# A change to a kernel

A Trainium2 kernel in Tile. Each change is traced through the code before it is run; then its result is given, and at the end why.

## The inputs

From the reference program:

~~~python
D_MODEL = 2048
BATCH = 1
SEQ = 512
DEPTH = 1
HEAD_DIM = 128
N_HEADS_A = 8
N_HEADS_B = 8
D_A = N_HEADS_A * HEAD_DIM
D_B = N_HEADS_B * HEAD_DIM
D_MIX = D_A + D_B
Q_RANK = 512
IDX_HEADS = 16
IDX_DIM = 64
TOPK_MAX = 256
N_BUCKETS = 32
MAX_DISTANCE = 128
Q_BLOCK = 128
N_GROUPS = 4
EXPERTS_PER_GROUP = 8
N_EXPERTS = N_GROUPS * EXPERTS_PER_GROUP
EXPERT_TOPK = 2
D_EXPERT = 512
MOE_BLOCK = 128
N_MOD = 6
EPS = 1e-6
IN_COLS = (Q_RANK, HEAD_DIM, HEAD_DIM, IDX_DIM, IDX_HEADS, D_B, D_B, D_B)
D_IN = sum(IN_COLS)
kernel_name = "hymba_dsa_stickbreak_hmoe_layer"
_drawn_inputs = setup_inputs
def setup_inputs(seed: int = 0) -> dict:
    key = jax.random.key(seed)
    ks = jax.random.split(key, 24)
    f = jnp.float32
    nrm = lambda k, shape, s: jax.random.normal(k, shape, f) * s
    L, D = DEPTH, D_MODEL
    return {
        "x": nrm(ks[0], (BATCH, SEQ, D), 1.0),
        "c": nrm(ks[1], (BATCH, D), 1.0),
        "w_mod": nrm(ks[2], (L, D, N_MOD * D), 0.5 * D ** -0.5),
        "b_mod": nrm(ks[3], (L, N_MOD * D), 0.02),
        "ln1_g": 1.0 + nrm(ks[4], (L, D), 0.02),
        "w_in": nrm(ks[5], (L, D, D_IN), D ** -0.5),
        "q_norm_g": 1.0 + nrm(ks[6], (L, Q_RANK), 0.02),
        "w_q_up": nrm(ks[7], (L, Q_RANK, D_A + IDX_HEADS * IDX_DIM), Q_RANK ** -0.5),
        "q_gain": 1.0 + nrm(ks[8], (L, HEAD_DIM), 0.02),
        "k_gain": 1.0 + nrm(ks[9], (L, HEAD_DIM), 0.02),
        "rel_bias": nrm(ks[10], (N_BUCKETS, N_HEADS_A), 0.5),
        "gn_a": 1.0 + nrm(ks[11], (L, D_A), 0.02),
        "gn_b": 1.0 + nrm(ks[12], (L, D_B), 0.02),
        "w_out": nrm(ks[13], (L, D_MIX, D), D_MIX ** -0.5),
        "ln2_g": 1.0 + nrm(ks[14], (L, D), 0.02),
        "router_g": nrm(ks[15], (L, D, N_GROUPS), D ** -0.5),
        "router_e": nrm(ks[16], (L, D, N_EXPERTS), D ** -0.5),
        "w_gate": nrm(ks[17], (L, N_EXPERTS, D, D_EXPERT), D ** -0.5),
        "w_up": nrm(ks[18], (L, N_EXPERTS, D, D_EXPERT), D ** -0.5),
        "w_down": nrm(ks[19], (L, N_EXPERTS, D_EXPERT, D), D_EXPERT ** -0.5),
    }
def setup_inputs(seed=0):
    import zlib
    import numpy as np
    out = dict(_drawn_inputs(seed))
    spreads = {}
    factors = {'ln1_g': 4.006,
     'q_norm_g': 4.74,
     'q_gain': 8.0,
     'k_gain': 8.0,
     'gn_a': 8.0,
     'gn_b': 7.873,
     'ln2_g': 4.507}
    for name, (base, spread) in spreads.items():
        noise = np.random.default_rng([zlib.crc32(name.encode()), seed]).standard_normal(out[name].shape)
        drawn = base * np.exp(spread * noise) if base else spread * noise
        out[name] = __import__('jax').numpy.asarray(drawn.astype(out[name].dtype))
    for name, factor in factors.items():
        out[name] = (out[name] * factor).astype(out[name].dtype)
    return out
~~~

## The kernel

This version passes the check below. Parts that the changes do not touch are left out, as marked.

~~~python
import math
from contextlib import ExitStack
import numpy as np
import concourse.bass as bass
import concourse.tile as tile
from concourse import mybir
from concourse.bass import ds
from concourse._compat import with_exitstack
F32 = mybir.dt.float32
F32R = mybir.dt.float32r
BF = mybir.dt.bfloat16
I32 = mybir.dt.int32
AF = mybir.ActivationFunctionType
OP = mybir.AluOpType
AX = mybir.AxisListType
PSUM = bass.MemoryType.PSUM
P = 128
S = 512
D = 2048
HD = 128
NA = 848
NE = 32
EPS = 1e-6
NEG = -1e30
SEL = -3e38
CAP = 64
V_SC1, V_SH1, V_SC2, V_SH2, V_LN1, V_LN2, V_C = (16 * i for i in range(7))
V_QN, V_QG, V_KG, V_GA, V_GB = 112, 116, 117, 118, 126
NV = 134
C_ID, C_US, C_CM, C_SK, C_EI, C_D8, C_D4, C_K, C_T = 0, 128, 256, 384, 400, 432, 440, 444, 508
NC_ = 516
AWAY = 4096
ORDER = ("B0", "B4", "Q2", "Q3", "Q0", "Q1", "B1", "B3", "B5")
SEGS = ("B0 B4 Q2 Q3", "Q0 Q1 B1", "B3", "B5", "O0 O1", "O2 O3 O4 O5")
MODS = (5, 7, 4, 11, 4, 30)
RATES = (1.2, 1.4, 1.1, 1.5, 0.6, 0.95, 0.2, 0.8, 0.65)
ROOM = (3, 3, 4)
PRE = 3
FAR = ("B0",)
SHARE = 6
CUT = (1280, 1280, 1536, 768)
class Lanes:
    def __init__(self, n):
        self.q, self.owed, self.k = [[] for _ in range(n)], 0.0, 0
    def add(self, lane, *gs):
        self.q[lane] += gs
    def tick(self, n=1.0):
        self.owed += n * len(self.q)
        while self.owed >= 1:
            self.owed -= 1
            q = self.q[self.k]
            self.k = (self.k + 1) % len(self.q)
            if q and next(q[0], StopIteration) is StopIteration:
                q.pop(0)
    def until(self, cond):
        while not cond():
            self.tick()
    def drain(self):
        self.until(lambda: not any(self.q))
@with_exitstack
def tile_hybrid_layer(ctx: ExitStack, tc, A, out, dbg=None):
# ... lines 62 to 65 left out
    sm = ctx.enter_context(tc.tile_pool(name="sm", bufs=1))
    big = ctx.enter_context(tc.tile_pool(name="big", bufs=23))
    ps = ctx.enter_context(tc.tile_pool(name="ps", bufs=4, space=PSUM))
    ctx.enter_context(tc.manual_schedule())
    def slot(shape, dt=F32, name="b"):
        t = big.tile(shape, dt, name=name, tag="b")
        return t
    def bank(tag, name, dt=F32):
        t = ps.tile([P, 512], dt, name=name, tag=tag)
        return t
    V, G, T, SC, Q = nc.vector, nc.gpsimd, nc.tensor, nc.scalar, nc.sync
    def act(o, i, f=AF.Copy, **kw):
        return SC.activation(o, i, f, **kw)
    def mm(o, l, r, start, stop, skip=False):
        return T.matmul(o, l, r, start=start, stop=stop, skip_group_check=skip)
    def debug(name, ap):
        if dbg is not None and name in dbg:
            G.dma_start(dbg[name], ap)
    def k2(shape, name, dt=F32):
        t = sm.tile(shape, dt, name=name, tag="k2", bufs=4)
        return t
    vecs = sm.tile([P, NV], F32, name="vecs")
    cst = sm.tile([P, NC_], F32, name="cst")
    ohd = k2([32, 384], "ohd")
    relb = sm.tile([32, 8], F32, name="relb")
    Q.dma_start(vecs, A["vecs"])
    xt = []
    def load_x(c):
        t = slot([P, 4, S], name=f"xt{c}")
        for e in range(2):
            Q.dma_start(t[:, 2 * e:2 * e + 2], xT.rearrange("(c e p j) t -> c e p j t", c=4, e=2, j=2)[c, e])
        xt.append(t)
# ... lines 98 to 101 left out
    one1 = sm.tile([P, 1], F32, name="one1")
    V.memset(one1, 1.0)
    mone1 = sm.tile([P, 1], F32, name="mone1")
    V.memset(mone1, -1.0)
    ones, mones = (t.to_broadcast([P, P]) for t in (one1, mone1))
    eps = sm.tile([P, 1], F32, name="eps")
    V.memset(eps, EPS)
    negU = sm.tile([P, P], F32, name="negU")
    cmask = cst[:, C_CM:C_CM + 128]
    ustrict = cst[:, C_US:C_US + 128]
    identb = sm.tile([P, P], BF, name="identb")
    smaskb = sm.tile([P, P], BF, name="smaskb")
    nc.scalar.preload_act_table_set("natural_log_exp_and_others")
    sil = sm.tile([P, 16], F32, name="sil")
# ... lines 116 to 119 left out
    def rstd(o, i, n):
        act(o, i, AF.Ln, scale=1.0 / n, bias=eps)
        act(o, o, AF.Exp, scale=-0.5)
        t = sm.tile(list(o.shape), F32, name="rt", tag="tmp", bufs=3)
        V.scalar_tensor_tensor(t, i, n * EPS, o, op0=OP.add, op1=OP.mult)
        V.scalar_tensor_tensor(t, t, 1.0 / n, o, op0=OP.mult, op1=OP.mult)
        V.tensor_scalar(t, t, -0.5, 1.5, op0=OP.mult, op1=OP.add)
        V.tensor_tensor(o, o, t, op=OP.mult)
# ... lines 128 to 136 left out
    CUTS = {SC2: CUT[0], SH2: CUT[1], G1: CUT[2], G2: CUT[3]}
    BCOL = 848
# ... lines 139 to 164 left out
    PIECES = tuple((256 * d, 256, 8) for d in range(8))
    items = []
    def halves(w):
        return [w] if w[0] == "A" else [w + (0,), w + (1,)]
# ... lines 169 to 177 left out
    def spread(ws, n):
        ws = [p for w in ws for p in halves(w)]
        for k, w in enumerate(ws):
            items.append(w)
            for _ in range(n * (k + 1) // len(ws) - n * k // len(ws)):
                items.append(later.pop(0))
    work = {n: [("B", int(n[1]), c) for c in range(4)] if n[0] == "B" else [("Q", int(n[1]))] for n in ORDER}
    OSEG = ((0, 0, 2), (1, 0, 2), (0, 2, 4), (1, 2, 4), (2, 0, 4), (3, 0, 4))
    work.update({f"O{k}": [("O", c, q) for q in range(a, b)] for k, (c, a, b) in enumerate(OSEG)})
    seg = [sum((work[n] for n in names.split()), []) for names in SEGS]
    for ws, n in zip(seg, MODS):
        spread(ws, n)
    n_phase1 = len(items)
    for n in range(NE // 2):
        items += [(k, 2 * n + r, c) for k in "gud" for c in range(4) for r in range(2)]
    raw, begun, n_loaded = {}, set(), 0
    def load_to(n):
        nonlocal n_loaded
        while n_loaded < min(n, len(items)):
            it = items[n_loaded]
            n_loaded += 1
            if it[0] in "BQO":
                it = it[:-1]
                if it in begun:
                    continue
                begun.add(it)
            ap, shape = src(it)
            t = slot(shape, name="w_" + "_".join(map(str, it)))
            if it[0] == "B":
                for e in range(2):
                    Q.dma_start(t[:, e], ap[:, e])
            else:
                Q.dma_start(t, ap)
            raw[it] = t
    deferred = []
    def later_run():
        for d in deferred:
            d[0] -= 1
        while deferred and deferred[0][0] <= 0:
            deferred.pop(0)[1]()
    modc = sm.tile([P, 64], F32, name="modc")
    a1, sh1, a2, sh2 = (modc[:, 16 * i:16 * i + 16] for i in range(4))
    accs, rowv = {}, {}
    def gemv(acc, w, s, cut, first):
        lo, hi = slice(0, cut), slice(cut, acc.shape[-1])
        if first:
            V.tensor_scalar(acc[:, lo], w[:, lo], s, None, op0=OP.mult)
            act(acc[:, hi], w[:, hi], AF.Identity, scale=s)
        else:
            V.scalar_tensor_tensor(acc[:, lo], w[:, lo], s, acc[:, lo], op0=OP.mult, op1=OP.add)
            act(w[:, hi], w[:, hi], AF.Identity, scale=s)
            G.tensor_tensor(acc[:, hi], acc[:, hi], w[:, hi], op=OP.add)
    def mod_chunk(v, c, q, lag):
        w = raw.pop(("m", v, c, q))
        if c is None:
            if q == 0:
                accs[v] = slot([P, D], name=f"accv{v}")
                if v in (G1, G2):
                    G.memset(accs[v], 0.0)
                    G.dma_start(accs[v][0:1], A["b_gate"][int(v == G2):int(v == G2) + 1])
            gemv(accs[v], w, sil[:, q:q + 1], CUTS[v], q == 0 and v not in (G1, G2))
            if q == 15:
                for b in range(4):
# ... lines 241 to 243 left out
        if q == 0:
            accs[v, c] = k2([P, n], f"acc{v}{c}") if v == SH1 and c else bank("at", f"md{v}{c}")
        acc = accs[v, c]
        for i in range(r):
            s = sil[:, r * q + i:r * q + i + 1]
            if v == SC1 or c == 0:
                k = 32 * (i % 4)
                mm(acc[k:k + 32, :n], s.to_broadcast([P, 32]), w[:, i], q == 0 and i < 4, r * q + i >= 12, True)
            else:
                gemv(acc, w[:, i], s, n * SHARE // 16, q == 0 and i == 0)
    def first_cols(c):
        o, n, _ = PIECES[c]
        return n // 256, slice(o // 128, (o + n) // 128)
    def turned(v, c):
        pb = accs.pop((v, c))
        e, k = first_cols(c)
        row = sm.tile([P, 256 * e], F32, name="row", tag="tmp", bufs=3)
# ... lines 261 to 272 left out
    def sh1_done(c):
        pb, acc = bank("at", f"sh1{c}"), accs.pop((SH1, c))
        e, k = first_cols(c)
        l = acc.rearrange("p (m q j) -> p m j q", m=e, j=2)
        for m in range(e):
            for j in range(2):
                for q in range(4):
                    qs = slice(32 * q, 32 * q + 32)
                    mm(pb[qs, 2 * m + j:2 * m + j + 1], l[:, m, j, qs], one1, True, True)
        V.tensor_tensor(sh1[:, k], pb[:, :2 * e], vecs[:, V_SH1 + k.start:V_SH1 + k.stop], op=OP.add)
# ... lines 283 to 301 left out
    def split(src_t, shape, name):
        h, l = slot(shape, F32R, name=name + "H"), slot(shape, F32R, name=name + "L")
        act(h, src_t)
        V.tensor_tensor(l, src_t, h.bitcast(F32), op=OP.subtract)
        return h, l
    def make_h(c, j):
        if j == 0:
            hH.append(slot([P, 4, S], F32R, name=f"h{c}H"))
            hL.append(slot([P, 4, S], F32R, name=f"h{c}L"))
        k = 4 * c + j
        t, h = xt[c][:, j], hH[c][:, j]
        act(t, t, AF.Identity, scale=a1[:, k:k + 1], bias=sh1[:, k:k + 1])
        act(h, t)
        V.tensor_tensor(hL[c][:, j], t, h.bitcast(F32), op=OP.subtract)
        if j == 3:
            debug(f"hH{c}", hH[c].bitcast(F32))
            debug(f"hL{c}", hL[c].bitcast(F32))
    HL, low_eng = {}, [V]
    def w_chunk(it):
        if it[0] == "A":
            HL[it] = split(raw.pop(it), [P, 2, NA], "wa")
            return
        h = it[-1]
        w = raw.pop(it[:-1]) if h else raw[it[:-1]]
        t = slot([P, 2, 2, 512], F32R, name="hl")
        s = w[:, h] if it[0] == "B" else w[:, 2 * h:2 * h + 2]
        act(t[:, 0], s)
        low_eng[0].tensor_tensor(t[:, 1], s, t[:, 0].bitcast(F32), op=OP.subtract)
        HL[it] = (t[:, 0], t[:, 1])
    AHEAD, LAG = 3, 2
    n_done = 0
    def advance(it, lag):
        nonlocal n_done
        target = it if isinstance(it, int) else items.index(it)
        while n_done <= target:
            load_to(n_done + 1 + AHEAD)
            cur = items[n_done]
            n_done += 1
            if cur[0] == "m":
                mod_chunk(*cur[1:], lag)
            else:
                w_chunk(cur)
        load_to(n_done + AHEAD)
    rb = sm.tile([P, S], F32, name="rb", tag="rb", bufs=2)
    pss = bank("at", "xss")
    for c in range(4):
        load_x(c)
    AHEAD = 6
    load_to(6)
    for c in range(4):
        sq = slot([P, 4, S], name=f"xsq{c}")
        act(sq, xt[c], AF.Square)
        sr = sm.tile([P, S], F32, name="sqr", tag="tmp", bufs=3)
# ... lines 355 to 357 left out
    def times_rb(c, js, eng):
        for j in js:
            eng.tensor_tensor(xt[c][:, j], xt[c][:, j], rb, op=OP.mult)
# ... lines 361 to 366 left out
    b31 = sm.tile([8, 1], F32, name="b31")
# ... lines 368 to 372 left out
    dram = ctx.enter_context(tc.tile_pool(name="dram", bufs=1, space=bass.MemoryType.DRAM))
    bd = dram.tile([8, 384], F32, name="bd")
# ... lines 375 to 395 left out
    def three(o, l, r, first, last):
        mm(o, l[0], r[0], first, False, True)
        mm(o, l[0], r[1], False, False, True)
        mm(o, l[1], r[0], False, last, True)
    def add_to(o, pb, first):
        if first:
            act(o, pb)
        else:
            V.tensor_tensor(o, o, pb, op=OP.add)
    def piece(d):
# ... lines 406 to 409 left out
        A, B = ({e: HL.pop(k + (e,)) for e in es} for k in (("A", c), ("B", 2, c)))
        first, last = d == 0, d == len(PIECES) - 1
        def w(W, j, cs):
            return [t[:, j % 2, cs] for t in W[j // 2]]
        def h(j, ts=slice(0, S)):
            return hH[c][:, j, ts], hL[c][:, j, ts]
        for j in js:
            for n in range(4):
                three(cq_ps[n], w(A, j, slice(128 * n, 128 * n + 128)), h(j), first and j == 0, last and j == 3)
            yield
        if last:
# ... lines 421 to 428 left out
        for i in range(2):
            pb = bank("at", "nat")
            for t in range(2):
                for j in js:
                    three(pb[:, 208 * t:208 * t + 208], h(j, slice(256 * i + 128 * t, 256 * i + 128 * t + 128)),
                          w(A, j, slice(640, 848)), j == js[0] and t == 0, j == js[-1])
            add_to(nat[:, 2 * i:2 * i + 2], pb[:, :416].rearrange("p (t n) -> p t n", t=2), first)
            yield
# ... lines 437 to 442 left out
    def prepare(d):
        o, n, r = PIECES[d]
        es = [(o // 512, o % 512 // 256 + e) for e in range(n // 256)]
        for v in (SH1, SC1):
# ... lines 447 to 449 left out
            for q in range(16 // r):
                advance(("m", v, d, q), 0)
                if (v, q) != (SC1, 16 // r - 1):
                    yield
            if d == 0 and v == SH1:
                for _ in turned(SH1, 0):
                    pass
# ... lines 457 to 469 left out
    def first_main():
        for it in early:
            advance(it, 0)
            yield
        yield from range(3 - PRE)
        for h in range(2):
            advance((ORDER[0][0], int(ORDER[0][1]), 0, h), 0)
            yield
# ... lines 478 to 488 left out
    AHEAD = 3
    ksq = sm.tile([P, S], F32, name="ksq", tag="tmp", bufs=3)
    act(ksq, kp, AF.Square)
    cqH, cqL = [], []
    def chain_a():
# ... lines 494 to 501 left out
        kd = sm.tile([P, 4, 2, 64], F32, name="kd", tag="tmp", bufs=3)
# ... lines 503 to 505 left out
        rc = sm.tile([P, S], F32, name="rc", tag="rb", bufs=2)
        rk = sm.tile([P, S], F32, name="rk", tag="rb", bufs=2)
# ... lines 508 to 519 left out
        kq = sm.tile([P, 1], F32, name="kq")
# ... lines 521 to 534 left out
    rq = sm.tile([P, 2, 4, 4], F32, name="rq")
    qb_done, kb_done, vb_done = [False, False], [True, False], [False, False]
    mbanks = {}
    def main_b(n, c, h):
        wH, wL = HL.pop(("B", n, c, h))
        if c == 0 and h == 0:
            mbanks["b"] = [bank("mm", f"B{n}{i}") for i in range(4)]
        pm = mbanks["b"]
        for i in range(4):
            for jj in range(2):
                j = 2 * h + jj
                first, last = c == 0 and j == 0, c == 3 and j == 3
                a, b = hH[c][:, j], hL[c][:, j]
                s = slice(128 * i, 128 * i + 128)
# ... lines 549 to 552 left out
                else:
                    mm(pm[i], a[:, s], wH[:, jj], first, False)
                    mm(pm[i], a[:, s], wL[:, jj], False, False)
                    mm(pm[i], b[:, s], wH[:, jj], False, last)
            if c == 3 and h == 1:
                lst = (qb, kb, vb)[n // 2]
                if i == 0:
# ... lines 560 to 564 left out
            yield
        if n == 5 and h == 1:
            h_left[0] -= 1
    def main_q(n, h):
# ... lines 569 to 572 left out
        for i in range(4):
# ... lines 574 to 585 left out
            yield
        if h == 1 and n < 2:
            lanes.add(2, q_norm(n))
    def q_norm(n):
        pq = bank("at", "qss")
        for i in range(4):
            sq = sm.tile([P, S], F32, name="qsq", tag="tmp", bufs=3)
            act(sq, qa[n][:, i], AF.Square)
            yield
            for tt in range(4):
                mm(pq[:, 4 * i + tt:4 * i + tt + 1], sq[:, 128 * tt:128 * tt + 128], one1, True, True)
        rstd(rq[:, n], pq[:, :16].rearrange("p (i t) -> p i t", i=4), HD)
        yield
        rq_done[n] = True
# ... lines 600 to 602 left out
    def index(i):
        W = 128 * (i + 1)
# ... lines 605 to 607 left out
        for h2 in range(0, 16, 2):
# ... lines 609 to 613 left out
            for k, pb in enumerate(pbs):
                rt = sm.tile([P, S], F32, name="rt", tag="tmp", bufs=3)
# ... lines 616 to 622 left out
    def topk(i):
        while not indexed[i]:
            yield
        W = 128 * (i + 1)
        acc = sel[i]
        for r in range(16):
            m8 = sm.tile([P, 8], F32, name="m8", tag="m8", bufs=2)
# ... lines 630 to 635 left out
    def dsa(i, hp):
        W = 128 * (i + 1)
        ts = slice(128 * i, 128 * i + 128)
        g, h0 = hp // 2, 2 * (hp % 2)
        while not (selected[i] and rq_done[g] and tb):
            yield
        both = slot([P, 2, 2, S], name="lg")
        lg, pT = both[:, 0], both[:, 1].rearrange("p a b -> p (a b)").rearrange("p (b n) -> p b n", b=4)
        nm = sm.tile([P, 6], F32, name="nm", tag="nm", bufs=2)
# ... lines 645 to 722 left out
    def stick_pv(h, buf):
# ... lines 724 to 732 left out
        else:
            t = sm.tile([P, S], F32, name="sqt", tag="tmp", bufs=3)
# ... lines 735 to 740 left out
    def room():
        return ROOM[0] if len(todo) > 4 else ROOM[1] if dsa_left[0] else ROOM[2] if h_left[0] > 2 else 5
    def sticks(left=0):
        while stick_left[0] > left:
            if weighed and vb_done[weighed[0][0] // 4]:
                yield from stick_pv(*weighed.pop(0))
            elif len(todo) > left and opened[0] < room() and kb_done[todo[0] // 4] and qb_done[todo[0] // 4]:
                yield from stick(todo.pop(0))
            else:
                yield
    stick_left = [8]
    oS = {}
    def norm_o(n, o, gn):
        while (dsa_left, stick_left)[n][0]:
            yield
        if n == 0:
            ss = [k2([P, S], "ssa")]
            act(ss[0], o[0][:, 0], AF.Square)
            for h in range(1, 8):
                sq = sm.tile([P, S], F32, name="osq", tag="tmp", bufs=3)
# ... lines 761 to 770 left out
        r = sm.tile([P, S], F32, name=f"ro{n}", tag="rb", bufs=2)
# ... lines 772 to 796 left out
    def steps(name, rate):
        for it in (it for it in main if it[0] + str(it[1]) == name):
            advance(it, LAG)
            nx = main.index(it) + (2 if name in FAR else 1)
            if nx < len(main):
                advance(main[nx], LAG)
            for _ in (main_b if it[0] == "B" else main_q)(*it[1:]):
                lanes.tick(rate)
            later_run()
    lanes.add(0, chain_a())
    lanes.add(1, make_tb())
    steps("B0", 0.5)
    lanes.drain()
    lanes.add(2, sticks(4))
    lanes.add(3, sticks(4))
    steps("B4", RATES[0])
    steps("Q2", RATES[0])
    steps("Q3", RATES[0])
    low_eng[0] = G
    lanes.add(0, index(1), index(2), index(3), sticks())
    lanes.add(1, topk(1), topk(2), topk(3), norm_o(0, qa, V_GA))
    steps("Q0", RATES[1])
    steps("Q1", RATES[1])
    lanes.add(2, *(dsa(i, hp) for i in range(4) for hp in (0, 2)), sticks())
    lanes.add(3, *(dsa(i, hp) for i in range(4) for hp in (1, 3)), sticks(), norm_o(1, qb, V_GB))
    steps("B1", RATES[2])
    steps("B3", RATES[3])
    low_eng[0] = V
    steps("B5", RATES[4])
    lanes.until(lambda: (0, 1) in oS)
    x_v = x.rearrange("(t p) d -> p t d", p=P)
    out_v = out.rearrange("(t p) d -> p t d", p=P)
    x1 = []
    ssx = sm.tile([P, 4, 4], F32, name="ssx")
    Rs = slot([P, 2, 16, 36], name="router")
    R0, R3 = Rs[:, 0], Rs[:, 1]
    G.dma_start(R0, A["router"].rearrange("p (j n) -> p j n", j=16))
    rowb = sm.tile([P, 36], F32, name="rowb")
    rt = [None]
    oneb = sm.tile([P, 1], BF, name="oneb")
    tokv = sm.tile([P, 4, 5], BF, name="tokv")
    def router_b():
        V.tensor_copy(identb, ustrict)
        V.tensor_copy(oneb, one1)
        V.tensor_copy(tokv[:, :, 0:2].rearrange("p t n -> p n t"),
                      cst[:, C_T:C_T + 8].rearrange("p (n t) -> p n t", n=2))
        pb = bank("at", "rowb")
        for j in range(16):
            mm(pb[:, :36], sh2[:, j:j + 1].to_broadcast([P, P]), R0[:, j], j == 0, j == 15)
        V.tensor_copy(rowb, pb[:, :36])
    def router_w():
        V.tensor_tensor(R3, R0, a2[:, :, None].to_broadcast([P, 16, 36]), op=OP.mult)
        rt[0] = bank("at", "router")
    def main_o(c, q, h, start, stop):
        wH, wL = HL.pop(("O", c, q, h))
        if start:
            mbanks["b"] = [bank("mm", f"O{c}{i}") for i in range(4)]
        if q == 0 and h == 0:
            xc = slot([P, 4, 512], name=f"x1_{c}")
            Q.dma_start(xc, x_v[:, :, 512 * c:512 * c + 512])
            x1.append(xc)
        pm = mbanks["b"]
        oH, oL = oS[q // 2, q % 2]
        for t in range(4):
            ts = slice(128 * t, 128 * t + 128)
            for jj in range(2):
                j = 2 * h + jj
                first, last = start and jj == 0, stop and jj == 1
                mm(pm[t], oH[:, j, ts], wH[:, jj], first, False)
                mm(pm[t], oH[:, j, ts], wL[:, jj], False, False)
                mm(pm[t], oL[:, j, ts], wH[:, jj], False, last)
            if (c, q, h) == (3, 3, 1):
                add_up(c, t, pm, V)
                keep(c, t)
                if t:
                    turn(c, t - 1)
                if t > 1:
                    route(c, t - 2)
            yield
        if stop:
            if c == 3:
                turn(c, 3)
                route(c, 2)
                route(c, 3)
                V.tensor_reduce(rs, ssx, axis=AX.X, op=OP.add)
                rstd(r2, rs, D)
            while len(deferred) > (2 if c == 3 else 0):
                later_run()
            if c < 3:
                for t in range(4):
                    add_up(c, t, pm, G)
                if q == 3:
                    keep(c)
                    lanes.add(0, resid(c))
    r2, rs = (sm.tile([P, 4], F32, name=n) for n in ("r2", "rs"))
    x1T = {}
    def add_up(c, t, pm, eng):
        tmp = sm.tile([P, S], F32, name="mix", tag="tmp", bufs=3)
        V.tensor_tensor(tmp, pm[t], rowv[G1][:, 512 * c:512 * c + 512], op=OP.mult)
        eng.tensor_tensor(x1[c][:, t], x1[c][:, t], tmp, op=OP.add)
    x1d = dram.tile([S, D], F32, name="x1d")
    def keep(c, t=None):
        ts = slice(0, 4) if t is None else slice(t, t + 1)
        G.dma_start(x1d.rearrange("(t p) d -> p t d", p=P)[:, ts, 512 * c:512 * c + 512], x1[c][:, ts])
    def turn(c, t):
        pt = bank("at", "x1t")
        for j in range(4):
            T.transpose(pt[:, 128 * j:128 * j + 128], x1[c][:, t].rearrange("p (k j) -> p j k", j=4)[:, j], ident)
        x1T[t] = sm.tile([P, S], F32, name="x1T", tag="rb", bufs=2)
        jk = sm.tile([P, S], F32, name="jk", tag="tmp", bufs=3)
        if (c, t) == (3, 3):
            act(jk, x1[c][:, t], AF.Square, accum_out=ssx[:, t, c:c + 1])
            act(x1T[t], pt)
        else:
            act(x1T[t], pt)
            act(jk, x1[c][:, t], AF.Square, accum_out=ssx[:, t, c:c + 1])
    def route(c, t):
        for j in range(4):
            mm(rt[0][:, 36 * t:36 * t + 36], x1T[t][:, 128 * j:128 * j + 128], R3[:, 4 * c + j],
               c == 0 and t == 0 and j == 0, c == 3 and t == 3 and j == 3, True)
    def resid(c):
        if c == 0:
            router_w()
        if c == 2:
            router_b()
        for t in range(5):
            if t < 4:
                turn(c, t)
            if t:
                route(c, t - 1)
            yield
        debug(f"x1_{c}", x1[c])
    seg_of = {("O", c, q, h): k for k, (c, a, b) in enumerate(OSEG) for q in range(a, b) for h in range(2)}
    main_os = list(seg_of)
    ends = {("O", c, b - 1, 1) for c, a, b in OSEG}
    starts = {("O", c, a, 0) for c, a, b in OSEG}
    for k, it in enumerate(main_os):
        if it == ("O", 0, 2, 0):
            lanes.until(lambda: (1, 1) in oS)
        if k == len(main_os) - 1:
            advance(n_phase1 - 1, 1)
            lanes.drain()
            xg = [slot([P, D], name="xg0")]
            G.memset(xg[0], 0.0)
        advance(main_os[min(k + 1, len(main_os) - 1)], LAG)
        for _ in main_o(*it[1:], it in starts, it in ends):
            lanes.tick(RATES[5 + min(seg_of[it], 3)])
        if k < len(main_os) - 1:
            later_run()
    lanes.drain()
    load_to(n_phase1 + 16)
    def st(shape, name):
        return sm.tile(shape, F32, name=name)
    lgt = k2([P, 4, 36], "lgt")
    V.tensor_tensor(lgt, rt[0][:, :144].rearrange("p (t e) -> p t e", t=4), r2[:, :, None].to_broadcast([P, 4, 36]),
                    op=OP.mult)
    V.tensor_tensor(lgt, lgt, rowb[:, None, :].to_broadcast([P, 4, 36]), op=OP.add)
    debug("lgt", lgt)
    gl, le = lgt[:, :, 0:4], lgt[:, :, 4:36].rearrange("p t (g e) -> p t g e", g=4)
    scratch, used = k2([P, 512], "scratch"), [0]
    def part(shape):
        n, o = math.prod(shape[1:]), used[0]
        used[0] += n
        v = scratch[:, o:o + n]
        return v if len(shape) == 2 else v.rearrange("p (a b) -> p a b", a=shape[1])
    def bc(v, n):
        return v[:, :, None].to_broadcast([P, 4, n])
    def exps(o, i, m, n, name):
        z = part([P, 4])
        V.tensor_tensor(o, i, bc(m, n), op=OP.subtract)
        act(o, o, AF.Exp)
        V.tensor_reduce(z, o, axis=AX.X, op=OP.add)
        V.reciprocal(z, z)
        return z
    def first_max(oh, m, i, order, n, name):
        V.reduce_max(out=m, in_=i, axis=AX.X)
        V.tensor_tensor(oh, i, bc(m, n), op=OP.is_equal)
        V.tensor_tensor(oh, oh, order[:, None, :].to_broadcast([P, 4, n]), op=OP.mult)
        w = part([P, 4])
        V.reduce_max(out=w, in_=oh, axis=AX.X)
        V.tensor_tensor(oh, oh, bc(w, n), op=OP.is_equal)
    slotk = cst[:, C_SK:C_SK + 16]
    pg, ohg, mg = part([P, 4, 4]), part([P, 4, 4]), part([P, 4])
    d4, d8 = cst[:, C_D4:C_D4 + 4], cst[:, C_D8:C_D8 + 8]
    first_max(ohg, mg, gl, d4, 4, "fmg")
    tmp = sm.tile([P, 4, 4, 8], F32, name="lsel", tag="tmp", bufs=3)
    V.tensor_tensor(tmp, le, ohg[:, :, :, None].to_broadcast([P, 4, 4, 8]), op=OP.mult)
    l8, p8 = part([P, 4, 8]), part([P, 4, 8])
    V.tensor_reduce(l8, tmp.rearrange("p t g e -> p t e g"), axis=AX.X, op=OP.add)
    oh1, oh2, m1, m2 = part([P, 4, 8]), part([P, 4, 8]), part([P, 4]), part([P, 4])
    first_max(oh1, m1, l8, d8, 8, "fm1")
    V.scalar_tensor_tensor(p8, oh1, NEG, l8, op0=OP.mult, op1=OP.add)
    first_max(oh2, m2, p8, d8, 8, "fm2")
    ohu = part([P, 4, 8])
    V.tensor_tensor(ohu, oh1, oh2, op=OP.add)
    M, Mu = k2([P, 2, 4, 32], "M"), sm.tile([P, 4, 32], BF, name="Mu")
    def spread_out(o, oh):
        V.tensor_tensor(o.rearrange("p t (g e) -> p t g e", g=4), ohg[:, :, :, None].to_broadcast([P, 4, 4, 8]),
                        oh[:, :, None, :].to_broadcast([P, 4, 4, 8]), op=OP.mult)
    spread_out(Mu, ohu)
    pp = bank("at", "pos")
    mm(pp[:, :128], identb, Mu.rearrange("p t e -> p (t e)"), True, False, True)
    for u in range(4):
        mm(pp[:, 32 * u + 32:160], oneb.to_broadcast([P, P]), Mu[:, u:u + 1].to_broadcast([P, 4 - u, 32]), False, u == 3,
           True)
    pos = pp[:, :128].rearrange("p (t e) -> p t e", t=4)
    ra, rb_ = part([P, 4]), part([P, 4])
    V.tensor_copy(tokv[:, :, 2], r2)
    V.tensor_tensor(ra, r2, tokv[:, :, 2], op=OP.subtract)
    V.tensor_copy(tokv[:, :, 3], ra)
    V.tensor_tensor(rb_, ra, tokv[:, :, 3], op=OP.subtract)
    V.tensor_copy(tokv[:, :, 4], rb_)
    pm0 = part([P, 4, 2])
    V.scalar_tensor_tensor(pm0, Mu[:, :, 0:2], float(-AWAY), pos[:, :, 0:2], op0=OP.mult, op1=OP.add)
    ohk = sm.tile([P, 4, 2, 64], BF, name="ohk", tag="tmp", bufs=3)
    V.tensor_tensor(ohk, cst[:, None, None, C_K:C_K + 64].to_broadcast([P, 4, 2, 64]),
                    pm0[:, :, :, None].to_broadcast([P, 4, 2, 64]), op=OP.is_equal)
    pf = bank("at", "first")
    for t in range(4):
        mm(pf[:, 0:5], ohk[:, t].rearrange("p e k -> p (e k)"), tokv[:, t], t == 0, t == 3)
    f5, g0 = st([P, 5], "f5"), sm.tile([P, 6], F32, name="gs", tag="gs", bufs=3)
    gi0 = sm.tile([P, 2], I32, name="gi0")
    V.tensor_copy(f5, pf[:, 0:5])
    for k in range(2):
        V.scalar_tensor_tensor(g0[:, k:k + 1], f5[:, 0:1], 2.0 * AWAY + k, f5[:, 1:2], op0=OP.add, op1=OP.add)
    V.tensor_copy(gi0, g0[:, 0:2])
    HALF = D // 2
    for k in range(2):
        G.indirect_dma_start(xg[0][:, HALF * k:HALF * k + HALF], None, x1d.rearrange("t (k n) -> (t k) n", k=2),
                             bass.IndirectOffsetOnAxis(ap=gi0[:, k:k + 1], axis=0), bounds_check=2 * S - 1,
                             oob_is_err=False)
    V.tensor_tensor(g0[:, 2:3], f5[:, 2:3], f5[:, 3:4], op=OP.add)
    V.tensor_tensor(g0[:, 2:3], g0[:, 2:3], f5[:, 4:5], op=OP.add)
    while deferred:
        later_run()
    for i, oh in enumerate((oh1, oh2)):
        spread_out(M[:, i], oh)
    posE = sm.tile([P, 4, 32], F32, name="posE", tag="tmp", bufs=3)
    V.tensor_tensor(posE, pos,
                    cst[:, None, C_EI:C_EI + 32].to_broadcast([P, 4, 32]), op=OP.add)
    key = st([P, 2, 4], "key")
    for i in range(2):
        kt = sm.tile([P, 4, 32], F32, name="kt", tag="tmp", bufs=3)
        V.tensor_tensor(kt, M[:, i], posE, op=OP.mult)
        V.tensor_reduce(key[:, i], kt, axis=AX.X, op=OP.add)
    cnt = st([P, 32], "cnt")
    V.tensor_copy(cnt, pp[:, 128:160])
    zg, gt = exps(pg, gl, mg, 4, "zg"), st([P, 2, 4], "gt")
    z8, p2 = exps(p8, l8, m1, 8, "z8"), part([P, 4])
    V.tensor_tensor(p8, p8, oh2, op=OP.mult)
    V.tensor_reduce(p2, p8, axis=AX.X, op=OP.add)
    V.tensor_tensor(p2, p2, z8, op=OP.mult)
    den = part([P, 4])
    V.tensor_tensor(den, z8, p2, op=OP.add)
    V.reciprocal(den, den)
    V.tensor_tensor(den, den, zg, op=OP.mult)
    V.tensor_tensor(gt[:, 0], z8, den, op=OP.mult)
    V.tensor_tensor(gt[:, 1], p2, den, op=OP.mult)
    debug("key", key)
    debug("gt", gt)
    def match(sk):
        oT = k2([P, S], "oT", F32R)
        t1 = sm.tile([P, S], F32, name="t1", tag="tmp", bufs=3)
        V.tensor_scalar(t1, rows[:, 0], sk, None, op0=OP.is_equal)
        V.scalar_tensor_tensor(oT, rows[:, 1], sk, t1, op0=OP.is_equal, op1=OP.add)
        return oT
    def find(sk, xs):
        oT = match(sk)
        g = sm.tile([P, 6], F32, name="gs", tag="gs", bufs=3)
        gi = sm.tile([P, 1], I32, name="gi", tag="gi", bufs=3)
        t2 = sm.tile([P, S], F32, name="t2", tag="tmp", bufs=3)
        V.scalar_tensor_tensor(t2, oT.bitcast(F32), 1.0, toki, op0=OP.mult, op1=OP.mult, accum_out=g[:, 0:1])
        V.tensor_scalar(g[:, 1:2], g[:, 0:1], float(AWAY), None, op0=OP.add)
        V.tensor_copy(gi, g[:, 1:2])
        G.indirect_dma_start(xs, None, x1d[:, :], bass.IndirectOffsetOnAxis(ap=gi[:, 0:1], axis=0),
                             bounds_check=S - 1, oob_is_err=False)
        t3 = sm.tile([P, S], F32, name="t3", tag="tmp", bufs=3)
        V.scalar_tensor_tensor(t3, oT.bitcast(F32), 1.0, rrow, op0=OP.mult, op1=OP.mult, accum_out=g[:, 2:3])
        return oT, g
    def gates(sk, g):
        for i in range(2):
            t2 = sm.tile([P, S], F32, name="t2", tag="tmp", bufs=3)
            V.scalar_tensor_tensor(t2, rows[:, i], sk, rows[:, 2 + i], op0=OP.is_equal, op1=OP.mult,
                                   accum_out=g[:, 3 + i:4 + i])
        V.tensor_tensor(g[:, 5:6], g[:, 3:4], g[:, 4:5], op=OP.add)
        return g[:, 5:6]
    def normed(xs, g, cs=slice(0, D)):
        V.tensor_scalar(xs[:, cs], xs[:, cs], g[:, 2:3], None, op0=OP.mult)
    def turn_x(xe, xs, c):
        pb = bank("at", "ga")
        for j in range(4):
            T.transpose(pb[:, 128 * j:128 * j + 128],
                        xs[:, 512 * c:512 * c + 512].rearrange("p (k j) -> p j k", j=4)[:, j], ident)
        for j in range(4):
            k = 4 * c + j
            act(xe[:, k], pb[:, 128 * j:128 * j + 128], AF.Identity, bias=sh2[:, k:k + 1], scale=a2[:, k:k + 1])
    def turn_first(xe, xs):
        for h, eng in enumerate((SC, V)):
            pb = bank("at", f"ga{h}")
            for i in range(2):
                T.transpose(pb[:, 128 * i:128 * i + 128],
                            xs[:, 0:512].rearrange("p (k j) -> p j k", j=4)[:, 2 * h + i], ident)
            for i in range(2):
                k, s = 2 * h + i, slice(128 * i, 128 * i + 128)
                if h:
                    V.tensor_scalar(xe[:, k], pb[:, s], a2[:, k:k + 1], sh2[:, k:k + 1], op0=OP.mult, op1=OP.add)
                else:
                    act(xe[:, k], pb[:, s], AF.Identity, bias=sh2[:, k:k + 1], scale=a2[:, k:k + 1])
    acc = x1
    def gated(y, g, yH, yL, q):
        cs = slice(512 * q, 512 * q + 512)
        yt = sm.tile([P, S], F32, name="yt", tag="tmp", bufs=3)
        V.scalar_tensor_tensor(yt, y, g, rowv[G2][:, cs], op0=OP.mult, op1=OP.mult)
        act(yH[:, cs], yt)
        V.tensor_tensor(yL[:, cs], yt, yH[:, cs].bitcast(F32), op=OP.subtract)
    def combine(oT, yH, yL, q, t, tag="at"):
        pb = bank(tag, "cb")
        cs = slice(512 * q, 512 * q + 512)
        ts = slice(128 * t, 128 * t + 128)
        mm(pb, oT[:, ts], yH[:, cs], True, False)
        mm(pb, oT[:, ts], yL[:, cs], False, True)
        return lambda: V.tensor_tensor(acc[q][:, t], pb, acc[q][:, t], op=OP.add)
    def add_pair(oT, yH, yL):
        for q in range(4):
            for f in [combine(oT, yH, yL, q, t, "mm") for t in range(4)]:
                f()
            yield
    def last_pair(oT, yH, yL):
        for q in range(4):
            for t in range(4):
                combine(oT, yH, yL, q, t)()
                if t % 2:
                    Q.dma_start(out_v[:, t - 1:t + 1, 512 * q:512 * q + 512], acc[q][:, t - 1:t + 1])
                yield
    AH = 14
    base = n_phase1
    def need(i, k, e, c):
        load_to(base + i + 1 + AH)
        return raw.pop((k, e, c))
    def flat(g):
        for _ in g:
            pass
    def gate_fn(pb):
        sg = sm.tile([P, S], F32, name="sg", tag="rb", bufs=2)
        act(sg, pb, AF.Silu)
        return sg
    def hidden(sg, pb):
        u = sm.tile([P, S], F32, name="u", tag="rb", bufs=2)
        V.tensor_tensor(u, sg, pb, op=OP.mult)
        return u
    def hidden_t(u):
        pt = bank("at", "uT")
        for f in range(4):
            T.transpose(pt[:, 128 * f:128 * f + 128], u[:, 128 * f:128 * f + 128], ident)
        uT = k2([P, S], "uT")
        act(uT, pt)
        return uT
    def down(py, uT, f, ws):
        for r in range(2):
            hs = slice(64 * r, 64 * r + 64)
            mm(py[hs], uT[:, 128 * f + 64 * r:128 * f + 64 * r + 64], ws[r], f == 0, f == 3, True)
    xe = slot([P, 16, P], name="xe")
    g = g0
    row_ps = [bank("mm", f"row{i}") if i < 4 else bank("at", "row4") for i in range(5)]
    for pb, col in zip(row_ps, (key[:, 0], key[:, 1], r2, gt[:, 0], gt[:, 1])):
        for t in range(4):
            mm(pb[:, 128 * t:128 * t + 128], col[:, t:t + 1].to_broadcast([P, P]), ident, True, True)
    for c in range(4):
        normed(xg[0], g, slice(512 * c, 512 * c + 512))
    turn_first(xe, xg[0])
    def make_rows():
        rows, more = slot([P, 4, S], name="rows"), slot([P, 2, S], name="more")
        G.dma_start(more[:, 1], A["toki"])
        for dst, pb in zip((rows[:, 0], rows[:, 1], more[:, 0], rows[:, 2], rows[:, 3]), row_ps):
            act(dst, pb)
        xg.append(slot([P, D], name="xg1"))
        G.memset(xg[1], 0.0)
        return rows, more[:, 0], more[:, 1]
    done = iter(())
    NP = NE // 2
    for n in range(NP):
        pgu = []
        i = 24 * n
        last = n == NP - 1
        for k in "gu":
            po = bank("at", k)
            pgu.append(po)
            for c in range(4):
                if (k, c) == (("g", 0) if n else ("u", 0)):
                    if n == 0:
                        rows, rrow, toki = make_rows()
                        oT = match(slotk[:, 0:1])
                    gate = gates(slotk[:, n:n + 1], g)
                    if not last:
                        after = find(slotk[:, n + 1:n + 2], xg[(n + 1) % 2])
                ws = [need(i + r, k, 2 * n + r, c) for r in range(2)]
                i += 2
                for j in range(4):
                    for r in range(2):
                        hs = slice(64 * r, 64 * r + 64)
                        mm(po[hs], xe[:, 4 * c + j, hs], ws[r][:, j], c == 0 and j == 0, c == 3 and j == 3, True)
                if n == 0 and k == "g" and c < 3:
                    turn_x(xe, xg[0], c + 1)
                if (k, c) in (("g", 2), ("u", 1)):
                    next(done, None)
            if k == "g":
                sg = gate_fn(po)
        u = hidden(sg, pgu[1])
        next(done, None)
        uT = hidden_t(u)
        next(done, None)
        flat(done)
        if not last:
            normed(xg[(n + 1) % 2], after[1])
            xe = slot([P, 16, P], name="xe")
        py = [bank("mm", f"y{q}") for q in range(4)]
        if last:
            yH, yL = slot([P, D], F32R, name="yH"), slot([P, D], F32R, name="yL")
            done = last_pair(oT, yH, yL)
        for f in range(4):
            ws = [need(i + r, "d", 2 * n + r, f) for r in range(2)]
            i += 2
            if last:
                for k in range(4):
                    down(py[f], uT, k, [w[:, k] for w in ws])
                gated(py[f], gate, yH, yL, f)
                for _ in range(4 if f else 0):
                    next(done)
                continue
            for q in range(4):
                down(py[q], uT, f, [w[:, 512 * q:512 * q + 512] for w in ws])
                if q % 2 and f < 2:
                    turn_x(xe, xg[(n + 1) % 2], 2 * f + q // 2)
        if last:
            break
        yH, yL = slot([P, D], F32R, name="yH"), slot([P, D], F32R, name="yL")
        for q in range(4):
            gated(py[q], gate, yH, yL, q)
        done = add_pair(oT, yH, yL)
        oT, g = after
    flat(done)
    nbk = st([P, 32], "nbk")
    V.tensor_scalar(nbk, cnt, float(CAP), None, op0=OP.is_gt)
    for b in range(1, 4):
        V.scalar_tensor_tensor(nbk, cnt, float(CAP + 128 * b), nbk, op0=OP.is_gt, op1=OP.add)
    tot = st([P, 1], "tot")
    toti = sm.tile([P, 1], I32, name="toti")
    V.tensor_reduce(tot, nbk, axis=AX.X, op=OP.add)
    V.tensor_copy(toti, tot)
    reg = nc.values_load(toti[0:1, 0:1], min_val=0, max_val=16,
                         skip_runtime_bounds_check_because="1024 assignments fill under 16 such blocks")
    with tc.If(reg > 0):
        ov = k2([P, 512], "ov")
        end = ov[:, 0:64].rearrange("p (i e) -> p i e", i=2)
        j32, ohe, pc = ov[:, 64:96], ov[:, 96:128], ov[:, 256:257]
        V.tensor_scalar(pc, slotk[:, 0:1], 512.0, -448.0, op0=OP.is_ge, op1=OP.mult)
        V.tensor_tensor(pc, pc, slotk[:, 0:1], op=OP.add)
        V.tensor_copy(end[:, 0], nbk)
        for i in range(5):
            k, a, b = 1 << i, end[:, i % 2], end[:, (i + 1) % 2]
            V.tensor_copy(b[:, :k], a[:, :k])
            V.tensor_tensor(b[:, k:], a[:, k:], a[:, :32 - k], op=OP.add)
        end = end[:, 1]
        num = ov[:, 257:258]
        V.memset(num, 0.0)
        with tc.For_i(0, reg, 1):
            oc = ov[:, 264:272]
            ei = sm.tile([P, 1], I32, name="ei")
            V.tensor_scalar(j32, end, num, None, op0=OP.is_le)
            V.tensor_reduce(oc[:, 0:1], j32, axis=AX.X, op=OP.add)
            V.tensor_copy(ei, oc[:, 0:1])
            V.tensor_scalar(oc[:, 1:2], oc[:, 0:1], 512.0, None, op0=OP.mult)
            V.tensor_scalar(ohe, cst[:, C_EI:C_EI + 32], oc[:, 1:2], None, op0=OP.is_equal)
            V.tensor_tensor(j32, end, nbk, op=OP.subtract)
            V.tensor_tensor(j32, j32, ohe, op=OP.mult)
            V.tensor_reduce(oc[:, 2:3], j32, axis=AX.X, op=OP.add)
            V.tensor_tensor(oc[:, 3:4], num, oc[:, 2:3], op=OP.subtract)
            V.tensor_scalar(oc[:, 3:4], oc[:, 3:4], 128.0, float(CAP), op0=OP.mult, op1=OP.add)
            V.tensor_tensor(oc[:, 3:4], oc[:, 3:4], oc[:, 1:2], op=OP.add)
            V.tensor_tensor(oc[:, 4:5], oc[:, 3:4], pc, op=OP.add)
            er = nc.values_load(ei[0:1, 0:1], engines=[mybir.EngineType.SP], min_val=0, max_val=NE - 1,
                                skip_runtime_bounds_check_because="a count of experts that end before a block")
            oT, g = find(oc[:, 4:5], xg[0])
            g = (g, gates(oc[:, 4:5], g))
            normed(xg[0], g[0])
            xo = slot([P, 16, P], name="xo")
            for c in range(4):
                turn_x(xo, xg[0], c)
            pgu = [bank("at", f"go{i}") for i in range(2)]
            for pk, wv in zip(pgu, (w_g_v, w_u_v)):
                for c in range(4):
                    w = slot([P, 4, 512], name="wo")
                    Q.dma_start(w, wv[ds(er, 1), c].rearrange("a p j f -> p (a j) f"))
                    for j in range(4):
                        mm(pk, xo[:, 4 * c + j], w[:, j], c == 0 and j == 0, c == 3 and j == 3)
            uT = hidden_t(hidden(gate_fn(pgu[0]), pgu[1]))
            py = [bank("mm", f"yo{i}") for i in range(4)]
            for f in range(4):
                w = slot([P, D], name="wo")
                Q.dma_start(w, w_d_v[ds(er, 1), f].rearrange("a p d -> p (a d)"))
                for q in range(4):
                    mm(py[q], uT[:, 128 * f:128 * f + 128], w[:, 512 * q:512 * q + 512], f == 0, f == 3)
            yH, yL = slot([P, D], F32R, name="yH"), slot([P, D], F32R, name="yL")
            for q in range(4):
                gated(py[q], g[1], yH, yL, q)
            for q in range(4):
                for t in range(4):
                    combine(oT, yH, yL, q, t)()
            V.tensor_scalar(num, num, 1.0, None, op0=OP.add)
        for q in range(4):
            Q.dma_start(out_v[:, :, 512 * q:512 * q + 512], acc[q])
_CST = None
def _constants():
    p = np.arange(128)
    cst = np.zeros((128, NC_), np.float32)
    cst[:, C_ID:C_ID + 128] = np.eye(128)
    cst[:, C_CM:C_CM + 128] = np.where(p[None, :] > p[:, None], NEG, 0.0)
    cst[:, C_US:C_US + 128] = (p[:, None] < p[None, :])
    key = (p // 64) * 512 + p % 64
    cst[:, C_SK:C_SK + 16] = key[:, None] + 1024 * np.arange(16)[None, :]
    cst[:, C_EI:C_EI + 32] = 512 * np.arange(32)[None, :]
    cst[:, C_D8:C_D8 + 8] = np.arange(8, 0, -1)[None, :]
    cst[:, C_D4:C_D4 + 4] = np.arange(4, 0, -1)[None, :]
    cst[:, C_K:C_K + 64] = np.arange(64)[None, :] - AWAY
    cst[:, C_T:C_T + 4] = 2 * p[:, None]
    cst[:, C_T + 4:C_T + 8] = 256 * np.arange(4)[None, :] - 2 * AWAY
    flip = (p[:, None] + p[None, :] == 127).astype(np.float32)
    d = 255 - np.arange(384)
    dd = np.maximum(d, 1).astype(np.float32)
    large = 16 + (np.log(dd / np.float32(16)) / np.float32(math.log(8)) * 16).astype(np.int32)
    b = np.where(d < 16, d, np.minimum(large, 31))
    ohd = ((b[None, :] == np.arange(32)[:, None]) & (d >= 0)[None, :]).astype(np.float32)
    return cst, ohd, flip
def _prepare(inputs):
    f = lambda n: np.asarray(inputs[n])
    fold = lambda v: v.reshape(4, 128, 4, -1).transpose(1, 0, 2, 3).reshape(128, -1)
    fold8 = lambda v: v.reshape(8, 128, 2).transpose(1, 0, 2).reshape(128, -1)
    tall = lambda v: v.reshape(-1, 128).T
    bm = f("b_mod").reshape(6, 2048)
    vecs = np.concatenate(
        [fold8(bm[1]), fold8(bm[0]), fold(bm[4]), fold(bm[3]), fold8(f("ln1_g")), fold(f("ln2_g")),
         f("c").reshape(128, 16), tall(f("q_norm_g")), tall(f("q_gain")), tall(f("k_gain")), tall(f("gn_a")),
         tall(f("gn_b"))], axis=1)
    cst, ohd, flip = _constants()
    a = {
        "x": f("x").reshape(512, 2048), "xT": f("x").reshape(512, 2048).T, "w_mod": f("w_mod")[0],
        "w_in": f("w_in")[0], "w_q_up": f("w_q_up")[0], "rel_bias": f("rel_bias"),
        "w_out": f("w_out")[0], "w_gate": f("w_gate")[0], "w_up": f("w_up")[0], "w_down": f("w_down")[0],
        "router": fold(np.concatenate([f("router_g")[0], f("router_e")[0]], axis=1)), "vecs": vecs, "b_gate": bm[[2, 5]], "cst": cst, "ohd": ohd, "flip": flip,
        "toki": np.tile(np.arange(512, dtype=np.float32) - AWAY, (128, 1)),
    }
    return {k: np.ascontiguousarray(v) for k, v in a.items()}
def kernel(**inputs):
    import concourse.bacc as bacc
    from concourse.bass_utils import run_bass_kernel_spmd
    arrays = _prepare(inputs)
    nc = bacc.Bacc("TRN2", target_bir_lowering=False, num_devices=1)
    aps = {n: nc.dram_tensor(f"in_{n}", a.shape, mybir.dt.from_np(a.dtype), kind="ExternalInput").ap()
           for n, a in arrays.items()}
    o = nc.dram_tensor("out_0_dram", (512, 2048), F32, kind="ExternalOutput").ap()
    with tile.TileContext(nc) as tc:
        tile_hybrid_layer(tc, aps, o)
    r = run_bass_kernel_spmd(nc, [{f"in_{n}": a for n, a in arrays.items()}], core_ids=[0])
    return r.results[0]["out_0_dram"].reshape(1, 512, 2048)
~~~

## The check

Each version is built for the chip and then run in the instruction-level simulator with its race detector on. The run must end, and the outputs must be finite and agree with the reference within bounds. A version can fail by a data race, a semaphore race, a deadlock, NaN or inf, wrong values, a read of memory that it has not written, or a refusal by the build. The simulator fills memory that was never written with NaN and refuses most reads of bytes that still belong to an earlier tile. Tile gives a tile its slot at its first write; tiles of one tag take their slots in the order in which the code first writes them, while other ready work may be reordered; a deadlock over slots is found when the kernel is built. The race detector takes semaphore waits and drains, with what follows from them, as order. Queue order serves between TensorE's matmuls and transposes, except in the row-tile case below; on another engine it does not order a compute instruction's write after an earlier compute instruction's read, whatever the distance. It also counts as data races, when nothing orders them, two engines on one PSUM bank and 32-partition quadrant, reads included; two matmuls from different row tiles of one tiling mode into one bank and quadrant; and two Pool instructions in which different Q7 cores both read or both write the same 16 partitions, the cores being counted from each operand's start partition. A wait on an engine's compute instruction covers its earlier compute instructions. Most reads of SBUF or PSUM bytes last written under another tensor's name are refused, padding included.

## Change 1, to the kernel above

~~~diff
--- before.py
+++ after.py
@@ -944,7 +944,7 @@
         if k < len(main_os) - 1:
             later_run()
     lanes.drain()
-    load_to(n_phase1 + 16)
+    load_to(n_phase1 + 17)
     def st(shape, name):
         return sm.tile(shape, F32, name=name)
     lgt = k2([P, 4, 36], "lgt")
~~~

### Trace

1. The diff has one hunk: `load_to(n_phase1 + 16)` becomes `load_to(n_phase1 + 17)`, after the last `lanes.drain()` and before routing. One more expert weight DMA is traced on `Q` there. It touches tag "b" of pool `big` (`bufs=23`), `raw` and `n_loaded`. No PSUM bank, explicit semaphore or shape changes.

2. Which item is added? `items += [(k, 2 * n + r, c) for k in "gud" for c in range(4) for r in range(2)]` gives, for n=0, offsets 0-7 as g, 8-15 as u, and 16 as ("d", 0, 0). The bound `min(n, len(items))` holds: 16 pairs of 24 items make 384 expert items. `src` is left out, but the same item is loaded by the same call later in the old code, so its shape and address do not change.

3. Is the item lost or loaded twice? `need` does `load_to(base + i + 1 + AH)` with AH = 14. For i=0 and i=1 the targets are base+15 and base+16, both no-ops. For i=2 the target is base+17: formerly it loaded offset 16, now it does nothing. i=3 gives base+18, as before. The `raw` key stays until `need(16, "d", 0, 0)` pops it. Data and order of items are intact.

4. How many slots are held at this place? `x1` has four tiles, one per c in `main_o`, and `acc = x1` is read by `combine` to the end: 4. `xg = [slot([P, D], name="xg0")]` is first written by `G.memset(xg[0], 0.0)` before the last `main_o`, and read later by `normed`, `turn_first` and `turn_x`: 1.

5. Does `rowv[G2]` take a slot? Its writer is left out. It is read as `rowv[G2][:, cs]` over four 512-column parts, beside fp32 operands, until the last `gated`. At fp32 that is 8 KiB per partition. Pool `big` takes 23 x 8 KiB = 184 KiB. The Trainium skill's SBUF page puts the usable space at about 208 KiB, leaving 24 KiB. In `sm`, "k2" takes 4 x 2 KiB, "tmp" 3 x 2 KiB and "rb" 2 x 2 KiB, 18 KiB in all, before `cst` (2064 bytes) and `vecs` (536 bytes). An 8 KiB row does not fit there, and the PSUM pool has its 8 banks under "mm" and "at". So it holds one tag-"b" slot: 1.

6. What else could be live? The `oS` tiles, the "hl" tiles and `Rs` have their last readers in `main_o` and `route`, ahead of this point; they release without help from the expert loop. Persistent tiles therefore total 4 + 1 + 1 = 6.

7. Old count: 6 + 16 weights = 22, then `xe = slot([P, 16, P], name="xe")`, 16 x 128 x 4 = 8 KiB, takes number 23. It fits exactly. New count: 6 + 17 = 23, all slots held, and `xe` is number 24.

8. Which comes first? The added DMA is written in the code before `turn_first(xe, xg[0])`, the first write of `xe`. Tiles of a tag take slots in that order, so offset 16 gets the last slot and `xe` must wait for a release.

9. Which release could come? Weights 0 and 1 are released by `mm(po[hs], xe[:, 4 * c + j, hs], ws[r][:, j], ...)`, which reads `xe`. The other weights are read later by the same loop or by `down`, which needs `uT` from it. `xg0` is last read for this pair by `turn_x(xe, xg[0], c + 1)` up to chunk 3, behind those matmuls and writing `xe`. `rowv[G2]` and `x1` are needed in `gated` and `combine`. Every holder waits on `xe`, and `xe` waits on a holder.

10. Does the later loop show that the count is too strict? At k="u", c=0 there are weights 8-21 (14), x1 (4), rowv[G2], `xe`, `rows`, `more`, `xg1`: 23. `need(8)` then asks for offset 22, a 24th. That DMA waits only for weight 8, whose matmul needs nothing behind it, so that place runs. The `xe` place differs because the waiting tile is itself the matmul's operand.

11. Forecast: the extra load exhausts the 23 slots just before `xe`, making a cycle between the first write of `xe` and the release of the first weight. It holds on every schedule and should be found when the kernel is built, as a deadlock over slots. The only unseen support is where `rowv[G2]` lives, which the space sum settles.

Verdict before the run: it deadlocks (chance of passing: 4 in 100).

### Result

The version deadlocked.

~~~text
DeadlockException: Deadlock detected!
Tile xe_6508 (needed by I-6541, InstActivation from kernel.py::78) is waiting for a slot of tag 'b' of pool 'big' (bufs=23); all of that tag's slots are held by accv5_5692, w_d_0_0_6409, w_g_0_0_6236, w_g_0_1_6270, w_g_0_2_6385, w_g_0_3_6389, w_g_1_0_6265, w_g_1_1_6383, w_g_1_2_6387, w_g_1_3_6391, w_u_0_0_6393, w_u_0_1_6397, w_u_0_2_6401, w_u_0_3_6405, w_u_1_0_6395, w_u_1_1_6399, w_u_1_2_6403, w_u_1_3_6407, x1_0_4794, x1_1_5006, x1_2_5543, x1_3_5963, xg0_6275.
If the tiles on a line above must be live at the same time, raise bufs= for their tag or give some of them another tag.
  line 1357, in kernel: with tile.TileContext(nc) as tc:
~~~

## Why change 1 failed

Another version passed the same check. Against the failing version:

~~~diff
--- before.py
+++ after.py
@@ -944,7 +944,7 @@
         if k < len(main_os) - 1:
             later_run()
     lanes.drain()
-    load_to(n_phase1 + 17)
+    load_to(n_phase1 + 16)
     def st(shape, name):
         return sm.tile(shape, F32, name=name)
     lgt = k2([P, 4, 36], "lgt")
@@ -1128,10 +1128,10 @@
                 if t % 2:
                     Q.dma_start(out_v[:, t - 1:t + 1, 512 * q:512 * q + 512], acc[q][:, t - 1:t + 1])
                 yield
-    AH = 14
+    AH = 12
     base = n_phase1
     def need(i, k, e, c):
-        load_to(base + i + 1 + AH)
+        load_to(base + i + 1 + (14 if i < 8 else AH))
         return raw.pop((k, e, c))
     def flat(g):
         for _ in g:
@@ -1189,14 +1189,14 @@
                     gate = gates(slotk[:, n:n + 1], g)
                     if not last:
                         after = find(slotk[:, n + 1:n + 2], xg[(n + 1) % 2])
+                if n == 0 and k == "g" and c < 3:
+                    turn_x(xe, xg[0], c + 1)
                 ws = [need(i + r, k, 2 * n + r, c) for r in range(2)]
                 i += 2
                 for j in range(4):
                     for r in range(2):
                         hs = slice(64 * r, 64 * r + 64)
                         mm(po[hs], xe[:, 4 * c + j, hs], ws[r][:, j], c == 0 and j == 0, c == 3 and j == 3, True)
-                if n == 0 and k == "g" and c < 3:
-                    turn_x(xe, xg[0], c + 1)
                 if (k, c) in (("g", 2), ("u", 1)):
                     next(done, None)
             if k == "g":
~~~

The slots of tag "b" decide it: `big` has `bufs=23`, and `load_to(n_phase1 + 17)` fills the last one before `xe` is written. The rule that tiles of one tag take slots in the order of their first writes comes from the check as stated. The message supplies the holders.

The 17 expert loads are eight `w_g`, eight `w_u` and `w_d_0_0`. With `x1_0` to `x1_3`, `accv5` and `xg0` that is 17 + 4 + 1 + 1 = 23. `xe` is number 24. Its waiting writer, I-6541, is an InstActivation from the `act` helper, likely the first `act(xe[:, k], ...)` in `turn_first`.

No holder can leave first. The `w_g` and `w_u` tiles are read by matmuls whose other operand is `xe`. `w_d_0_0` needs `uT`, which comes from those matmuls. `accv5` is read in `gated`, the `x1` tiles in `combine`, and `xg0` feeds `xe` itself through `turn_first` and `turn_x`.

In the repair, `load_to(n_phase1 + 16)` removes the cycle: 22 slots are held and `xe` takes the 23rd. This cures it: the `w_d_0_0` load falls to `need` at i=2, after `xe` has its slot.

On a chip. The build stops while the instructions are being ordered, so no program exists and nothing reaches a chip.

The trace in hindsight. Steps 7 to 9 decided it: 6 persistent tiles plus 17 weights, then `xe` as the 24th. The message lists exactly those holders.

Step 10 is false in "`xg1`: 23", "a 24th" and "waits only for weight 8". It leaves out `xg0`, which `find(..., xg[(n + 1) % 2])` writes again at n=1, so that tile stays live. The count is 14 + 4 + 1 + 5 = 24, so `xg1` already waits for weight 8, and offset 22 is the 25th and needs a second release, that of weight 9. Those waits end because the matmuls of weights 8 and 9 need neither `xg1` nor offset 22, so the step's conclusion stands.

The writer of `rowv[G2]` is left out; step 5 inferred its slot from space, and `accv5` among the holders confirms one such 8 KiB tile.

To carry over. When a prefetch of tiles is deepened by even one, count the live tiles of that tag at the next first write in code order, and check whether any holder can be released without the tile that is waiting.
